# A change to a kernel

A Trainium2 kernel in Tile. Each change is traced through the code before it is run; then its result is given, and at the end why.

## The inputs

From the reference program:

~~~python
D_MODEL = 1024
BATCH = 1
SEQ = 256
DEPTH = 1
MEM_LEN = 256
EPS = 1e-6
M_HEADS = 4
M_DV = D_MODEL // 8
M_DQK = M_DV // 2
M_CONV = 4
M_CHUNK = 64
A_HEADS = 8
A_KV_HEADS = 2
A_DH = 64
WINDOW = 128
A_BLOCK = 128
X_HEADS = 4
X_DH = D_MODEL // X_HEADS
P_HEADS = 8
P_NKEYS = 128
P_EXPERTS = P_NKEYS * P_NKEYS
P_KEY_DIM = 128
P_TOPK = 16
P_TOKEN_BLOCK = 128
IN_SIZES = (M_HEADS * M_DQK, M_HEADS * M_DQK, M_HEADS * M_DV, M_HEADS * M_DV, M_HEADS, M_HEADS,
            A_HEADS * A_DH, A_KV_HEADS * A_DH, A_KV_HEADS * A_DH)
P_IN = sum(IN_SIZES)
MIX_WIDTH = M_HEADS * M_DV + A_HEADS * A_DH
PLE_DIM = 256
GLA_HEADS = 4
GLA_DK = D_MODEL // 8
GLA_DV = D_MODEL // 4
GLA_GATE_RANK = 16
GLA_GATE_TAU = 16.0
GLA_CHUNK = 64
MOBA_HEADS = 8
MOBA_DH = D_MODEL // 8
MOBA_BLOCK = 256
MOBA_TOPK = 3
MOBA_QCHUNK = 32
D_FF = 4 * D_MODEL
N_IN = sum(IN_SPLITS)
_drawn_inputs = setup_inputs
def setup_inputs(seed=0):
    out = dict(first_inputs(seed))
    for name, value in second_inputs(seed + 1).items():
        if name != "x":
            out[name + "_2"] = value
    return out
def setup_inputs(seed=0):
    import zlib
    import numpy as np
    out = dict(_drawn_inputs(seed))
    spreads = {}
    factors = {'g_mix': 3.775,
     'conv_b': 5.956,
     'b_igate': 200.0,
     'g_mhead': 7.543,
     'sinks': 6.415,
     'g_cross': 8.0,
     'g_mem': 8.0,
     'g_ffn': 8.0,
     'w_pq': 3.794,
     'sub_keys1': 3.843,
     'sub_keys2': 3.874,
     'expert_down': 4.24,
     'expert_up': 3.765,
     'g_final': 2.697,
     'norm_mix_2': 3.126,
     'gla_gate_b_2': 7.831,
     'gla_out_norm_2': 7.355,
     'moba_q_norm_2': 8.0,
     'moba_k_norm_2': 8.0,
     'norm_ple_2': 200.0,
     'norm_mlp_2': 8.0,
     'p_2': 6.369,
     'w_ple_gate_2': 8.0,
     'w_ple_2': 6.352}
    for name, (base, spread) in spreads.items():
        noise = np.random.default_rng([zlib.crc32(name.encode()), seed]).standard_normal(out[name].shape)
        drawn = base * np.exp(spread * noise) if base else spread * noise
        out[name] = __import__('jax').numpy.asarray(drawn.astype(out[name].dtype))
    for name, factor in factors.items():
        out[name] = (out[name] * factor).astype(out[name].dtype)
    return out
~~~

## The kernel

This version passes the check below. Parts that the changes do not touch are left out, as marked.

~~~python
from contextlib import ExitStack
import numpy as np
import concourse.bass as bass
import concourse.tile as tile
from concourse import mybir
from concourse._compat import with_exitstack
import concourse._compat as _compat
def _quiet(msg, *args, **kwargs):
    pass
_compat.warn_once_per_call_stack = _quiet
_compat.log.warn_once_per_call_stack = _quiet
FT = mybir.dt.float32
FR = mybir.dt.float32r
I32 = mybir.dt.int32
F16 = mybir.dt.float16
U32 = mybir.dt.uint32
AF = mybir.ActivationFunctionType
OP = mybir.AluOpType
AX = mybir.AxisListType
PSUM = bass.MemoryType.PSUM
EPS = 1e-6
NEG = -1.0e30
COLS = {}
_n = 0
for _name, _w in (("g_mix", 8), ("g_mem", 8), ("g_cross", 8), ("g_ffn", 8), ("g_final", 8), ("norm_mix", 8),
                  ("norm_mlp", 8), ("norm_ple", 8), ("conv_w", 16), ("conv_b", 4), ("gate_b", 4)):
    COLS[_name] = (_n, _n + _w)
    _n += _w
NCOL = _n
ROWS = {}
_n = 0
for _name, _w in (("b_if", 8), ("sinks", 8), ("g_mhead", 512), ("out_norm", 1024), ("k_norm", 128), ("q_norm", 128)):
    ROWS[_name] = (_n, _n + _w)
    _n += _w
NROW = _n
CHUNKS = {}
_n = 0
for _name, _w in (("avg", 3), ("aq", 4), ("mk", 2), ("mq", 2), ("mv", 4), ("mo", 4), ("xk", 8), ("xv", 8),
                  ("wo", 8), ("xq", 8), ("xo", 8), ("pq", 16), ("lr", 1), ("gk", 4), ("gq", 4), ("gv", 8), ("bk", 8),
                  ("bq", 8), ("bv", 8), ("gr", 8), ("ga", 8), ("gb", 8), ("wa", 8), ("wb", 8), ("wo2", 8), ("up", 32),
                  ("dn", 32), ("ple", 2), ("pg", 8)):
    CHUNKS[_name] = (_n, _n + _w)
    _n += _w
NCHUNK = _n
FIRST = ("mv", "aq:3-4", "avg", "aq:0-3", "mk", "mq", "mo", "xk")
SECOND = ("bk", "bq", "lr", "gv:4-8", "gk:0-3", "bv:4-8", "gk:3-4", "gq", "gv:0-4", "bv:0-4", "gr", "ga", "gb")
ORDER = FIRST + ("wo", "xv:0-4", "xq", "xv:4-8", "xo", "pq", "DOWN", "UP") + SECOND + (
    "wb", "wa", "wo2", "up", "dn", "ple", "pg")
GATE = 32768.0
PAUSES = {("norm0", 1): 1, ("mlstm", 12): 1, ("window", 0): 1, ("window", 3): 2, ("norms", 0): 1, ("norms", 2): 1,
          ("along", 1): 2, ("stream", 0): 1, ("stream", 1): -3, ("stream", 2): -2, ("stream", 4): 1, ("stream", 5): 1,
          ("keys", 0): 1, ("keys", 1): 1, ("keys", 2): 3, ("keys", 3): 1, ("keys", 4): 2, ("queries", 1): 3,
          ("gla", 8): 1, ("gla_out", 2): 1}
PLAN = {"mv0": ("AV",), "aq0": ("AG",), "aq1": ("AV",), "mk0": ("AG",), "wo3": ("AV", "AG"), "wo6": ("AG",),
        "down52": ("AV",), "upw0": ("AV", "AG"), "upw122": ("AG",), "bk1": ("AV",),
        "bq3": ("AG", "AG", "AV"), "bq5": ("AG",), "gk0": ("AV", "AV", "AG"), "gk2": ("AV",), "bv1": ("VG", "AG"),
        "wb0": ("AV", "AG"), "wa0": ("AG",), "wa7": ("AG", "AG", "AV"), "wo23": ("AV", "AV", "AG"), "wo26": ("AG",),
        "up0": ("AV",), "up3": ("AG",), "up5": ("AV", "AV", "AG"), "dn21": ("AV", "AG")}
def chunks(s):
    name, _, part = s.partition(":")
    a, b = CHUNKS[name]
    return [(name, i) for i in (range(*map(int, part.split("-"))) if part else range(b - a))]
class Stream:
    def __init__(self, nc, raw, split, order, depth, ahead):
        self.nc, self.raw, self.split = nc, raw, split
        self.order, self.depth, self.ahead = order, depth, ahead
        self.loaded = self.cut = self.taken = 0
        self.raws, self.parts = {}, {}
        self.plan, self.pattern = {}, ()
    @staticmethod
    def halves(c):
        return (slice(0, 512), slice(512, 1024)) if c == 0 else (slice(0, 1024),)
    def load(self, upto):
        while self.loaded < min(upto, len(self.order)):
            t = self.raw.tile([128, 1024], FT, tag="raw", name="raw")
            for o in self.halves(self.loaded):
                self.nc.sync.dma_start(t[:, o], self.order[self.loaded][1][:, o])
            self.raws[self.loaded] = t
            self.loaded += 1
    def cut_upto(self, upto):
        while self.cut < min(upto, len(self.order)):
            self.load(self.cut + self.depth)
            c = self.cut
            raw = self.raws.pop(c)
            hi = self.split.tile([128, 1024], FR, tag="hi", name="hi")
            lo = self.split.tile([128, 1024], FR, tag="lo", name="lo")
            self.pattern = self.plan.get(self.order[c][0], self.pattern)
            first, second = self.pattern[c % len(self.pattern)]
            for o in self.halves(c):
                if first == "V":
                    self.nc.vector.tensor_copy(hi[:, o], raw[:, o])
                else:
                    self.nc.scalar.copy(hi[:, o], raw[:, o])
                (self.nc.vector if second == "V" else self.nc.gpsimd).tensor_tensor(lo[:, o], raw[:, o], hi[:, o],
                                                                                   op=OP.subtract)
            self.parts[c] = (hi, lo)
            self.cut += 1
    def take(self, name, kept=0):
        assert self.order[self.taken][0] == name, (self.order[self.taken][0], name)
        self.cut_upto(self.taken + self.ahead - kept)
        c = self.taken
        self.taken += 1
        return self.parts.pop(c)
class Chains:
    def __init__(self):
        self.out, self.live = set(), {}
        self.gate, self.held = None, []
    def start(self, name, gen, key=None):
        self.live[name] = [gen, 0, -1, key or name]
    def _step(self, name):
        ch = self.live[name]
        try:
            ch[1] = next(ch[0])
            ch[2] += 1
            if isinstance(ch[1], str):
                ch[1] = (ch[1],)
            if not isinstance(ch[1], tuple):
                ch[1] = max(1, ch[1] + PAUSES.get((ch[3], ch[2]), 0))
        except StopIteration:
            del self.live[name]
            self.out.add(name)
    def evac(self, name, fns):
        self.held.append((name, fns))
        self.flush()
        self.tick()
    def flush(self):
        while self.held and self.gate not in self.live:
            name, fns = self.held.pop(0)
            for fn in fns:
                fn()
            self.out.add(name)
    def tick(self):
        for name in list(self.live):
            ch = self.live[name]
            if isinstance(ch[1], tuple):
                if not self.out.issuperset(ch[1]):
                    continue
                ch[1] = PAUSES.get((ch[3], ch[2]), 0) + 1
            if ch[1] > 1:
                ch[1] -= 1
                continue
            self._step(name)
        self.flush()
    def finish(self, name):
        while name in self.live:
            w = self.live[name][1]
            assert not isinstance(w, tuple) or self.out.issuperset(w), (name, w)
            self._step(name)
        self.flush()
@with_exitstack
def block_kernel(ctx, tc, xT, memT, pT, wst, dwn, upw, keysT, gate_w2, cols, rows, out):
    nc = tc.nc
    V, A, G, T = nc.vector, nc.scalar, nc.gpsimd, nc.tensor
    ctx.enter_context(tc.manual_schedule())
    const = ctx.enter_context(tc.tile_pool(name="const", bufs=1))
    rawp = ctx.enter_context(tc.tile_pool(name="rawp", bufs=4))
    splitp = ctx.enter_context(tc.tile_pool(name="splitp", bufs=3))
    resid = ctx.enter_context(tc.tile_pool(name="resid", bufs=1))
# ... lines 159 to 171 left out
    ones = const.tile([128, 128], FT)
    V.memset(ones, 1.0)
    hT = resid.tile([128, 8, 256], FT)
    XH = resid.tile([128, 8, 256], FR)
    XL = resid.tile([128, 8, 256], FR)
    colt = const.tile([128, NCOL], FT)
    nc.scalar.dma_start(colt, cols)
    xv_ = xT.rearrange("(k p) t -> p k t", p=128)
    for i in range(4):
        nc.sync.dma_start(hT[:, 2 * i:2 * i + 2], xv_[:, 2 * i:2 * i + 2])
        ws.load(i + 1)
    jp = const.tile([128, 128], FT)
    G.iota(jp, pattern=[[1, 128]], base=0, channel_multiplier=-1, allow_small_or_imprecise_dtypes=True)
    iota = const.tile([128, 128], FT)
    G.iota(iota, pattern=[[1, 128]], base=0, channel_multiplier=0, allow_small_or_imprecise_dtypes=True)
    iota2 = const.tile([128, 128, 2], F16)
    V.tensor_copy(iota2, iota[:, :, None].to_broadcast([128, 128, 2]))
    ident = const.tile([128, 128], FT)
    V.tensor_scalar(ident, jp, 0.0, None, op0=OP.is_equal)
    gfm = const.tile([128, 8], FT)
    warmed = const.tile([128, 8], FT)
    rn = const.tile([128, 4], FT)
    nwm = const.tile([128, 16], FT)
    nwi = const.tile([128, 16], I32)
    nww = const.tile([128, 16], FT)
    nwh = const.tile([128, 16], FT)
    acc = resid.tile([128, 256], FT)
    Rb = resid.tile([128, 256], FT)
    def col(name, i=0):
        a, _ = COLS[name]
        return colt[:, a + i:a + i + 1]
    def bank(pool, tag, **kw):
        return pool.tile([128, 512], FT, tag=tag, name=tag, bufs={"mm": 5, "at": 3}[tag], **kw)
    def rsqrt(y, a, scale):
        m = nwm[:, 0:a.shape[1]]
        V.tensor_scalar(m, a, scale, EPS, op0=OP.mult, op1=OP.add)
        newton(y, m)
    def newton(y, m):
        n = m.shape[1]
        i, w, h = nwi[:, 0:n], nww[:, 0:n], nwh[:, 0:n]
        V.tensor_scalar(i, m.bitcast(I32), 1, None, op0=OP.logical_shift_right)
        V.tensor_scalar(h, m, -0.5, None, op0=OP.mult)
        V.tensor_scalar(y.bitcast(I32), i, -1.0, float(0x5F3759DF), op0=OP.mult, op1=OP.add)
        cs = [slice(k, k + 1) for k in range(n)] if n <= 2 else [slice(0, n)]
        for _ in range(3):
            if n > 2:
                V.tensor_tensor(w, y, y, op=OP.mult)
            for c in cs:
                if n > 2:
                    V.tensor_tensor(w, w, h, op=OP.mult)
                else:
                    V.scalar_tensor_tensor(w[:, c], y[:, c], h[:, c], y[:, c], op0=OP.mult, op1=OP.mult)
            for c in cs:
                V.scalar_tensor_tensor(y[:, c], w[:, c], 1.5, y[:, c], op0=OP.add, op1=OP.mult)
    def parts(n, src, g, hi, lo):
        A.activation(hi[:, n], src[:, n], AF.Copy, scale=g)
        V.scalar_tensor_tensor(lo[:, n], src[:, n], g, hi[:, n], op0=OP.mult, op1=OP.subtract)
    def prep(n, src, g, hi, lo, sq):
        parts(n, src, g, hi, lo)
        if n == 0:
            A.activation(acc, src[:, n], AF.Square)
        else:
            q = sq.tile([128, 256], FT, tag="sq", name="sq", bufs=2)
            A.activation(q, src[:, n], AF.Square)
            V.tensor_tensor(acc, acc, q, op=OP.add)
    def spread(pool, tag, nat, dst, tmp):
        ps = bank(pool, tag)[:, 0:256]
        for tb in range(2):
            T.matmul(ps[:, tb * 128:tb * 128 + 128], lhsT=ones, rhs=tmp[:, tb], start=True, stop=True)
        A.copy(dst, ps)
    def norm_chain(pool, tag, work, nat, dst, total=None, gap=1):
        yield 0
        total = acc if total is None else total
        ps = bank(pool, tag)
        for tb in range(2):
            T.matmul(ps[:, tb:tb + 1], lhsT=total[:, tb * 128:tb * 128 + 128], rhs=ones[:, 0:1], start=True, stop=True)
        rsqrt(nat, ps[:, 0:2], 1.0 / 1024)
        dg = work.tile([128, 2, 128], FT, tag="dg", name="dg")
        for tb in range(2):
            V.tensor_scalar(dg[:, tb], ident, nat[:, tb:tb + 1], None, op0=OP.mult)
        yield gap
        spread(pool, tag, nat, dst, dg)
    def mm3(ps, wh, wl, xh, xl, start, stop):
        T.matmul(ps, lhsT=wh, rhs=xh, start=start, stop=False)
        T.matmul(ps, lhsT=wh, rhs=xl, start=False, stop=False)
        T.matmul(ps, lhsT=wl, rhs=xh, start=False, stop=stop)
    def unit_T(pool, name, xs, evac, ks=range(8), needs=()):
        for c in needs:
            ch.finish(c)
        wh, wl = ws.take(name)
        ps = bank(pool, "mm")[:, :256]
        for i, kd in enumerate(ks):
            mm3(ps, wh[:, kd * 128:kd * 128 + 128], wl[:, kd * 128:kd * 128 + 128], xs[0][:, kd], xs[1][:, kd],
                i == 0, i == 7)
        ch.evac(name, [lambda: evac(ps)])
    def pair_T(pool, units, xs, at=6):
        took = [(ws.take(name, k), bank(pool, "mm")[:, :256]) for k, (name, _) in enumerate(units)]
        for ks in (range(at), range(at, 8)):
            for (wh, wl), ps in took:
                for kd in ks:
                    mm3(ps, wh[:, kd * 128:kd * 128 + 128], wl[:, kd * 128:kd * 128 + 128], xs[0][:, kd], xs[1][:, kd],
                        kd == 0, kd == 7)
        for (name, evac), (_, ps) in zip(units, took):
            ch.evac(name, [lambda evac=evac, ps=ps: evac(ps)])
    def unit_N(pool, names, xs, evac, n=512, needs=()):
        for c in needs:
            ch.finish(c)
        pss = [bank(pool, "mm")[:, :n] for _ in range(2)]
        per = 1024 // n
        for c, name in enumerate(names):
            wh, wl = ws.take(name)
            for kd in range(c * per, min(c * per + per, 8)):
                k = kd - c * per
                for tb in range(2):
                    xh, xl = (x[:, kd, tb * 128:tb * 128 + 128] for x in xs)
                    h, l = (w[:, k * n:k * n + n] for w in (wh, wl))
                    T.matmul(pss[tb], lhsT=xh, rhs=h, start=kd == 0, stop=False)
                    T.matmul(pss[tb], lhsT=xh, rhs=l, start=False, stop=False)
                    T.matmul(pss[tb], lhsT=xl, rhs=h, start=False, stop=kd == 7)
            if c < len(names) - 1:
                ch.tick()
        ch.evac(names[-1], [lambda tb=tb: evac(tb, pss[tb]) for tb in range(2)])
    def cut(hi, lo, src):
        A.copy(hi, src)
        V.tensor_tensor(lo, src, hi, op=OP.subtract)
    def times(dst):
        return lambda ps: V.tensor_tensor(dst, ps, Rb, op=OP.mult)
    def add_and_prep(n, gname, work):
        def evac(ps):
            V.tensor_tensor(hT[:, n], ps, hT[:, n], op=OP.add)
            prep(n, hT, col(gname, n), XH, XL, work)
        return evac
    xs = (XH, XL)
    with ExitStack() as es:
        wk = es.enter_context(tc.tile_pool(name="wk", bufs=1))
        psA = es.enter_context(tc.tile_pool(name="psA", bufs=4, space=PSUM))
        rowt = wk.tile([128, 528], FT)
        warm = bank(psA, "at")
        for i in range(14):
            T.matmul(warm[:, 0:128], lhsT=ones, rhs=ones, start=True, stop=True)
        A.activation(warmed, ones[:, 0:8], AF.Copy, scale=ones[:, 0:1])
        G.tensor_tensor(gfm, colt[:, COLS["g_final"][0]:COLS["g_final"][1]],
                        colt[:, COLS["norm_mix"][0]:COLS["norm_mix"][1]], op=OP.mult)
        tri = wk.tile([128, 128], FT)
        G.tensor_scalar(tri, jp, 0.0, None, op0=OP.is_ge)
        maskA = wk.tile([128, 384], FT)
        G.tensor_scalar(maskA[:, 0:128], jp, 0.0, NEG, op0=OP.is_gt, op1=OP.mult)
        G.tensor_scalar(maskA[:, 128:256], jp, 0.0, NEG, op0=OP.is_le, op1=OP.mult)
        G.tensor_copy(maskA[:, 256:384], maskA[:, 0:128])
        sel = wk.tile([4, 4, 128], FT)
        G.tensor_copy(sel, ident[0:4, 0:4, None].to_broadcast([4, 4, 128]))
        memt = wk.tile([128, 8, 256], FT, tag="t8", name="memt")
        for i in range(4):
            for n in (2 * i, 2 * i + 1):
                A.activation(XH[:, n], hT[:, n], AF.Copy, scale=col("g_mix", n))
            if i < 3:
                ws.cut_upto(i + 1)
            for n in (2 * i, 2 * i + 1):
                V.scalar_tensor_tensor(XL[:, n], hT[:, n], col("g_mix", n), XH[:, n], op0=OP.mult, op1=OP.subtract)
        rx = rn[:, 0:2]
        def first_norm():
            yield 1
            nc.scalar.dma_start(rowt, bass.AP(tensor=rows.tensor, offset=rows.offset, ap=[[0, 128], [1, 528]]))
            for i in range(4):
                k2 = slice(2 * i, 2 * i + 2)
                A.activation(memt[:, k2], hT[:, k2], AF.Square)
                if i > 0:
                    G.tensor_tensor(memt[:, 0:2], memt[:, 0:2], memt[:, k2], op=OP.add)
            G.tensor_tensor(acc, memt[:, 0], memt[:, 1], op=OP.add)
            yield 2
            yield from norm_chain(psA, "at", wk, rx, Rb)
        ch.start("norm", first_norm(), "norm0")
        memh = wk.tile([128, 8, 256], FR)
        meml = wk.tile([128, 8, 256], FR)
        accm = wk.tile([128, 256], FT)
        Rm = wk.tile([128, 256], FT)
        rm = wk.tile([128, 2], FT)
        def mem_chain():
            yield "mv3"
            nc.sync.dma_start(memt, memT.rearrange("(k p) t -> p k t", p=128))
            yield "avg2"
            for i in range(5):
                if i < 4:
                    for n in (2 * i, 2 * i + 1):
                        parts(n, memt, col("g_mem", n), memh, meml)
                if i > 0:
                    k2 = slice(2 * i - 2, 2 * i)
                    A.activation(memt[:, k2], memt[:, k2], AF.Square)
                    if i > 1:
                        G.tensor_tensor(memt[:, 0:2], memt[:, 0:2], memt[:, k2], op=OP.add)
                yield 1
            G.tensor_tensor(accm, memt[:, 0], memt[:, 1], op=OP.add)
            yield 1
            yield from norm_chain(psA, "at", wk, rm, Rm, total=accm, gap=2)
        ch.start("mem", mem_chain())
        av = wk.tile([128, 2, 128], FT)
        gz = wk.tile([128, 2, 8], FT)
        em = wk.tile([128, 2, 4], FT)
        rs = wk.tile([128, 2, 4], FT)
        m16 = wk.tile([128, 4096], FT, tag="m16", name="m16")
        E, W = (m16[:, o:o + 1536].rearrange("p (h s) -> p h s", h=4) for o in (0, 1536))
        n16 = wk.tile([128, 4116], FT, tag="n16", name="n16")
        cin = n16[:, 0:1036].rearrange("p (b t) -> p b t", b=4)
        num = n16[:, 1036:2068].rearrange("p (a h d) -> p a h d", a=2, h=4)
        gs, hm = (n16[:, o:o + 1024].rearrange("p (a d) -> p a d", a=2) for o in (2068, 3092))
        V.memset(cin[:, :, 0:3], 0.0)
        cv = m16[:, 3072:4096].rearrange("p (b t) -> p b t", b=4)
        v1 = wk.tile([128, 2, 4, 130], FT)
        G.memset(v1[:, :, :, 128:130], 1.0)
        mixh = wk.tile([128, 8, 256], FR, tag="mixh", name="mixh")
        mixl = wk.tile([128, 8, 256], FR, tag="mixl", name="mixl")
        def mlstm():
            yield "avg2"
            zf = gz[:, :, 4:8]
            lf = wk.tile([128, 2, 4], FT)
            tg = wk.tile([128, 2, 4], FT)
            bs = wk.tile([128, 2, 4], FT)
            V.scalar_tensor_tensor(tg, zf, -1.0, zf, op0=OP.mult, op1=OP.min)
            A.activation(tg, tg, AF.Exp)
            A.activation(tg, tg, AF.Ln, bias=1.0)
            V.scalar_tensor_tensor(lf, zf, 0.0, tg, op0=OP.min, op1=OP.subtract)
            yield 2
            bps = bank(psA, "at")
            T.matmul(bps[:, 0:4], lhsT=tri, rhs=lf[:, 0], start=True, stop=True)
            T.matmul(bps[:, 4:8], lhsT=ones, rhs=lf[:, 0], start=True, stop=False)
            T.matmul(bps[:, 4:8], lhsT=tri, rhs=lf[:, 1], start=False, stop=True)
            V.tensor_copy(bs, bps[:, 0:8].rearrange("p (a b) -> p a b", a=2))
            V.tensor_tensor(rs, gz[:, :, 0:4], bs, op=OP.subtract)
            yield 1
            rps = bank(psA, "at")
            for tb in range(2):
                T.transpose(rps[0:4, tb * 128:tb * 128 + 128], rs[:, tb], ident)
            rT = wk.tile([4, 256], FT)
            V.tensor_copy(rT, rps[0:4, 0:256])
            mT = wk.tile([4, 256], FT)
            V.tensor_tensor_scan(mT, rT, rT, 0.0, op0=OP.max, op1=OP.max)
            yield 1
            mps = bank(psA, "at")
            for tb in range(2):
                T.transpose(mps[:, tb * 4:tb * 4 + 4], mT[:, tb * 128:tb * 128 + 128], ident[0:4, 0:4])
            V.tensor_tensor(em, mps[:, 0:8].rearrange("p (a b) -> p a b", a=2), bs, op=OP.add)
            A.activation(em, em, AF.Exp, scale=-1.0)
            for hp in range(2):
                mb = bank(psA, "at")
                for i in range(2):
                    h = 2 * hp + i
                    T.matmul(mb[:, i * 256:i * 256 + 256], lhsT=sel[:, h], rhs=mT, start=True, stop=True)
                for i in range(2):
                    h = 2 * hp + i
                    V.tensor_scalar(E[:, h, 0:256], mb[:, i * 256:i * 256 + 256], rs[:, 0, h:h + 1], 0.0,
                                    op0=OP.subtract, op1=OP.max)
                    V.tensor_scalar(E[:, h, 256:384], mb[:, i * 256 + 128:i * 256 + 256], rs[:, 1, h:h + 1], 0.0,
                                    op0=OP.subtract, op1=OP.max)
                yield 1
            A.activation(E, E, AF.Exp, scale=-1.0)
            for c0 in (0, 256):
                G.affine_select(E[:, :, c0:c0 + 128], E[:, :, c0:c0 + 128], pattern=[[0, 4], [1, 128]],
                                compare_op=OP.is_ge, fill=0.0, base=0, channel_multiplier=-1)
            yield "mk0", "mk1", "mq0", "mq1"
# ... lines 431 to 445 left out
            den = wk.tile([128, 8], FT)
            ssq = wk.tile([128, 8], FT)
            rh = wk.tile([128, 8], FT)
            for tb in range(2):
                for hp in range(2):
# ... lines 451 to 461 left out
                    for i in range(2):
                        h = 2 * hp + i
                        scr = wk.tile([128, 128], FT, tag="scr", name="scr")
# ... lines 465 to 493 left out
        akT = wk.tile([128, 256], FT)
        akn = wk.tile([128, 2, 128], FT)
        aqT = wk.tile([128, 4, 256], FT)
        spans = ((0, 128), (128, 384))
        def window():
            sA = wk.tile([128, 8, 384], FT, tag="t12", name="sA")
            mxA = wk.tile([128, 8, 2], FT)
            esk = wk.tile([128, 8, 2], FT)
            smA = wk.tile([128, 8, 2], FT)
# ... lines 503 to 541 left out
            for b in range(6):
# ... lines 543 to 548 left out
                if 0 < b < 5:
# ... lines 550 to 555 left out
                    o = outs[b - 1] = wk.tile([128, 2, 128], FT, tag="oW", name="oW")
# ... lines 557 to 559 left out
                if b < 4:
                    for h in (b, b + 4):
# ... lines 562 to 564 left out
                        pas[h] = wk.tile([128, 384], FT, tag="pA", name="pA", bufs=2)
                        A.copy(pas[h], tp)
        def ev_avg(tb, ps):
            A.activation(av[:, tb], ps[:, 0:128], AF.Copy, scale=rx[:, tb:tb + 1])
            A.activation(akn[:, tb], ps[:, 136:264], AF.Copy, scale=rx[:, tb:tb + 1])
            V.scalar_tensor_tensor(gz[:, tb], ps[:, 128:136], rx[:, tb:tb + 1], rowt[:, 0:8], op0=OP.mult, op1=OP.add)
        def ev_conv(ps, b):
            V.tensor_tensor(cin[:, b, 3:259], ps, Rb, op=OP.mult)
            c0 = COLS["conv_w"][0] + 4 * b
            V.tensor_scalar(cv[:, b], cin[:, b, 0:256], colt[:, c0:c0 + 1], col("conv_b", b), op0=OP.mult, op1=OP.add)
            for j in range(1, 4):
                V.scalar_tensor_tensor(cv[:, b], cin[:, b, j:j + 256], colt[:, c0 + j:c0 + j + 1], cv[:, b],
                                       op0=OP.mult, op1=OP.add)
        def ev_mo(tb, ps):
            A.activation(gs[:, tb], ps, AF.Sigmoid, scale=rx[:, tb:tb + 1])
            G.tensor_tensor(gs[:, tb], gs[:, tb], rowt[:, 16:528], op=OP.mult)
        ch.start("window", window())
        ch.start("mlstm", mlstm())
        kxh = wk.tile([128, 8, 256], FR)
        kxl = wk.tile([128, 8, 256], FR, tag="t8", name="kxl")
        def split_times(hi, lo, by, eng):
            def evac(ps):
                q = wk.tile([128, 256], FT, tag="sq", name="sq", bufs=2)
                V.tensor_tensor(q, ps, by, op=OP.mult)
                A.copy(hi, q)
                eng.tensor_tensor(lo, q, hi, op=OP.subtract)
            return evac
        vx = wk.tile([128, 2, 2, 1024], FR)
        def unit_first(name, i):
            key = f"{name}{i}"
            if name == "mv":
                unit_N(psA, [f"mv{k}" for k in range(4)], xs,
                       lambda tb, ps: A.activation(v1[:, tb, :, 0:128], ps.rearrange("p (h d) -> p h d", h=4), AF.Copy,
                                                   scale=rx[:, tb:tb + 1]))
            elif name == "mo":
                unit_N(psA, [f"mo{k}" for k in range(4)], xs, ev_mo)
# ... lines 601 to 606 left out
            else:
                unit_T(psA, key, (memh, meml), split_times(kxh[:, i], kxl[:, i], Rm, G), needs=("mem",))
        for s in FIRST:
            for name, i in chunks(s):
                if i == 0 or name not in ("mv", "mo", "avg"):
                    unit_first(name, i)
        for n in range(8):
            unit_T(psA, f"wo{n}", (mixh, mixl), add_and_prep(n, "g_cross", wk), ks=(4, 5, 6, 7, 0, 1, 2, 3),
                   needs=("window", "mlstm"))
        qx = wk.tile([128, 2, 8, 256], FR, tag="n16", name="qx")
        oh = wk.tile([128, 8, 256], FR, tag="mixh", name="oh")
        ol = wk.tile([128, 8, 256], FR, tag="mixl", name="ol")
        P = wk.tile([128, 4, 2, 256], FT, tag="t12", name="P")
        PT = wk.tile([128, 2, 4, 2, 256], FR, tag="m16", name="PT")
        def cross():
            mx = wk.tile([128, 4, 2], FT)
            sm = wk.tile([128, 4, 2], FT)
# ... lines 624 to 650 left out
            for h in range(4):
# ... lines 652 to 658 left out
                cut(oh[:, 2 * h:2 * h + 2], ol[:, 2 * h:2 * h + 2], ps.rearrange("p (a t) -> p a t", a=2))
        ch.start("norm", norm_chain(psA, "at", wk, rn[:, 2:4], Rb), "norm1")
        ch.start("cross", cross())
        def unit_xv(g):
            def ev(tb, ps):
                hi, lo = (vx[:, k, tb, g * 512:g * 512 + 512] for k in range(2))
                A.activation(hi, ps, AF.Copy, scale=rm[:, tb:tb + 1])
                V.scalar_tensor_tensor(lo, ps, rm[:, tb:tb + 1], hi, op0=OP.mult, op1=OP.subtract)
            unit_N(psA, [f"xv{g * 4 + i}" for i in range(4)], (memh, meml), ev)
        unit_xv(0)
        for n in range(8):
            unit_T(psA, f"xq{n}", xs, split_times(qx[:, 0, n], qx[:, 1, n], Rb, V))
        unit_xv(1)
        for n in range(8):
            unit_T(psA, f"xo{n}", (oh, ol), add_and_prep(n, "g_ffn", wk), needs=("cross",))
    with ExitStack() as es:
        big = es.enter_context(tc.tile_pool(name="big", bufs=1))
        eD = es.enter_context(ExitStack())
        psD = eD.enter_context(tc.tile_pool(name="psD", bufs=4, space=PSUM))
        cb = big.tile([128, 128, 256], FT)
        eT = big.tile([128, 2, 256], F16)
        gT = big.tile([128, 2, 256], F16)
# ... lines 681 to 683 left out
        def carve(shape, dt=FT):
            nonlocal base
            n = int(np.prod(shape[1:]))
            ap = flat[:, base:base + n]
            base += n
            if dt is not FT:
                ap = ap.bitcast(dt)
            if len(shape) == 3:
                ap = ap.rearrange("p (a b) -> p a b", a=shape[1])
            elif len(shape) == 4:
                ap = ap.rearrange("p (a b c) -> p a b c", a=shape[1], b=shape[2])
            return ap
# ... lines 696 to 713 left out
        class _Dg:
            @staticmethod
            def tile(*a, **k):
                return dgt
        ch.start("norm", norm_chain(psD, "at", _Dg, rn[:, 0:2], Rb), "norm2")
        pair_T(psD, [(f"pq{n}", times(qh[:, n])) for n in range(2)], xs)
        for n in range(2, 16):
            unit_T(psD, f"pq{n}", xs, times(qh[:, n]))
        def scores(tb, q4):
            ps = bank(psD, "at")
            for i in range(4):
                hh = q4 * 4 + i
                T.matmul(ps[:, i * 128:i * 128 + 128], lhsT=qh[:, hh, tb * 128:tb * 128 + 128], rhs=kt[:, hh % 2],
                         start=True, stop=True)
            return ps
        held = {}
        for n in range(10):
            if n < 8:
                V.scalar_tensor_tensor(xn[:, n], hT[:, n], col("g_ffn", n), Rb, op0=OP.mult, op1=OP.mult)
                A.copy(XH[:, n], xn[:, n])
                held[n] = scores(n // 4, n % 4)
# ... lines 735 to 739 left out
        def top16(vals, idx, src, scratch):
            V.max(vals[:, 0:8], src)
            V.max_index(idx[:, 0:8], vals[:, 0:8], src)
            V.match_replace(scratch, vals[:, 0:8], src, -3.0e38)
            V.max(vals[:, 8:16], scratch)
            V.max_index(idx[:, 8:16], vals[:, 8:16], scratch)
# ... lines 746 to 788 left out
        def hots(t, o, part):
            def of(x):
                return x[:, t:t + 8].rearrange("p (a s) -> p a s", s=2)[:, :, None, :].to_broadcast(pairs)
            keys = iota2[:, None].to_broadcast(pairs)
            if part == 0:
                V.tensor_tensor(o[:, 0], of(eT[:, 0]), keys, op=OP.is_equal)
                V.tensor_tensor(o[:, 1], of(eT[:, 1]), keys, op=OP.is_equal)
            else:
                V.tensor_tensor(o[:, 2], o[:, 1], of(gT[:, 1]), op=OP.mult)
                V.tensor_tensor(o[:, 1], o[:, 1], of(gT[:, 0]), op=OP.mult)
        def gating():
            yield "routing"
            ready = {}
            def make(t, part):
                if part == 0:
                    ready[t] = big.tile([128, 3, 4, 128, 2], F16, tag="hots", name="hots", bufs=2)
                hots(t, ready[t], part)
# ... lines 806 to 827 left out
        def ev_down(ps, j):
            t = front["t"]
            if t < 256:
                A.activation(cb[:, j, t:256], ps[:, t:256], AF.Gelu)
            if t > 0:
                A.activation(ps[:, 0:t], ps[:, 0:t], AF.Gelu)
                V.tensor_tensor(cb[:, j, 0:t], ps[:, 0:t], cb[:, j, 0:t], op=OP.mult)
            front["j"] = j + 1
# ... lines 836 to 841 left out
        def coef(j):
            hi, lo = (big.tile([128, 256], FR, tag="ring", name="ring", bufs=8) for _ in range(2))
            A.activation(hi, cb[:, j], AF.Copy, scale=1.0 / GATE)
            V.scalar_tensor_tensor(lo, cb[:, j], 1.0 / GATE, hi, op0=OP.mult, op1=OP.subtract)
            coefs[j] = hi, lo
        eD.close()
        psB = ctx.enter_context(tc.tile_pool(name="psB", bufs=4, space=PSUM))
# ... lines 849 to 851 left out
        def up(j, w, n):
            o = sums[n // 2][:, (n % 2) * 256:(n % 2) * 256 + 256]
            wh, wl = (x[:, n * 128:n * 128 + 128] for x in w)
            ch, cl = coefs[j]
            T.matmul(o, lhsT=wh, rhs=ch, start=j == 0 and n % 2 == 0, stop=False)
            T.matmul(o, lhsT=wh, rhs=cl, start=False, stop=False)
            T.matmul(o, lhsT=wl, rhs=ch, start=False, stop=j == 127 and n % 2 == 1)
# ... lines 859 to 864 left out
        sq1, sq2 = (flat[:, o:o + 2048].rearrange("p (k t) -> p k t", k=8) for o in (0, 2048))
        def total(i):
            V.tensor_tensor(sq1[:, 0:2], sq1[:, 0:2], sq1[:, 2 * i:2 * i + 2], op=OP.add)
            G.tensor_tensor(sq2[:, 0:2], sq2[:, 0:2], sq2[:, 2 * i:2 * i + 2], op=OP.add)
        def square(i):
            k2 = slice(2 * i, 2 * i + 2)
            A.activation(sq1[:, k2], hT[:, k2], AF.Square)
# ... lines 872 to 890 left out
    with ExitStack() as es:
        wk = es.enter_context(tc.tile_pool(name="wk2", bufs=1))
        psA = psB
        R1 = wk.tile([128, 256], FT)
        rowt = wk.tile([128, 1280], FT)
        w2 = wk.tile([16, 512], FT)
        rr = wk.tile([128, 2], FT)
        m1 = wk.tile([128, 2], FT)
        dg = wk.tile([128, 2, 128], FT, tag="dg", name="dg")
        def norms():
            yield 2
            for n in range(8):
                A.activation(sq2[:, n], hT[:, n], AF.Square, scale=col("g_final", n))
            for i in range(1, 4):
                total(i)
            V.tensor_tensor(sq1[:, 0], sq1[:, 0], sq1[:, 1], op=OP.add)
            G.tensor_tensor(sq2[:, 0], sq2[:, 0], sq2[:, 1], op=OP.add)
# ... lines 908 to 920 left out
            yield 1
        def along():
            yield "norms"
            yield 1
            spread(psA, "at", rr, Rb, dg)
        def stream():
            yield "along"
            yield 2
            r1 = rn[:, 0:2]
# ... lines 930 to 935 left out
            for n in range(8):
                V.scalar_tensor_tensor(hT[:, n], hT[:, n], col("g_final", n), R1, op0=OP.mult, op1=OP.mult)
                if n % 2:
                    yield 1
        ch.gate = "norms"
        ch.start("norms", norms())
        ch.start("along", along())
        ch.start("stream", stream())
        rst = wk.tile([128, 16, 64], FT, tag="t12", name="rst")
        amask = wk.tile([128, 2, 128], U32)
        tq = wk.tile([128, 128], FT)
        kg = wk.tile([128, 128], FT)
        lrT = wk.tile([16, 256], FT)
        gl = wk.tile([128, 4, 4, 256], FT, tag="t16a", name="gl")
        z, B, ex, gkT = gl[:, 0], gl[:, 1], gl[:, 2], gl[:, 3]
        gm = wk.tile([128, 4, 4, 256], FT, tag="t16b", name="gm")
# ... lines 952 to 957 left out
        qn = wk.tile([128, 2, 1024], FT, tag="t8a", name="qn")
        q2 = wk.tile([128, 4, 128], FT)
        og = wk.tile([128, 2, 2, 1024], FT, tag="t16d", name="og")
        on, gr = og[:, 0], og[:, 1]
        rA = wk.tile([128, 8], FT)
        ssq = wk.tile([128, 8], FT)
        kn = wk.tile([128, 2, 1024], FT, tag="t8b", name="kn")
        qk = wk.tile([128, 2, 8, 256], FT, tag="t16c", name="qk")
        qT, kT = qk[:, 0], qk[:, 1]
        ssk = wk.tile([128, 16], FT)
        rk = wk.tile([128, 16], FT)
        rq = wk.tile([128, 16], FT)
        state = {}
        def gla():
# ... lines 972 to 992 left out
            dec = wk.tile([128, 4, 4], FT)
# ... lines 994 to 1015 left out
            S = wk.tile([128, 4, 256], FT, tag="t12", name="S")
# ... lines 1017 to 1034 left out
            for h in range(4):
# ... lines 1036 to 1041 left out
                for tb in range(2):
                    scr = wk.tile([128, 256], FT, tag="scr", name="scr")
# ... lines 1044 to 1046 left out
            rsqrt(rA, ssq, 1.0 / 256)
        def keys():
            yield "bk3", "bk7"
            V.tensor_tensor(kg, rowt[:, 1024:1152], rowt[:, 1152:1280], op=OP.mult)
            rsqrt(rk, ssk, 1.0 / 128)
            for q in range(4):
                for h in (2 * q, 2 * q + 1):
                    for tb in range(2):
                        kk = kn[:, tb, h * 128:h * 128 + 128]
                        V.scalar_tensor_tensor(kk, kk, rk[:, tb * 8 + h:tb * 8 + h + 1], kg, op0=OP.mult, op1=OP.mult)
                yield 1
                turn(kT, kn, q)
        dmask = wk.tile([128, 128], FT)
        def setup():
            yield "norms"
            yield 1
            nc.scalar.dma_start(w2, gate_w2)
            nc.scalar.dma_start(rowt, bass.AP(tensor=rows.tensor, offset=rows.offset + 528, ap=[[0, 128], [1, 1280]]))
            G.memset(rst, 1.0)
            G.memset(rst[:, :, 0:1], 0.0)
            G.memset(aT, 0.0)
            V.tensor_scalar(tq, jp, 0.0, None, op0=OP.is_ge)
            V.tensor_copy(amask, tq[:, None, :].to_broadcast([128, 2, 128]))
            V.tensor_scalar(dmask, jp, 0.0, NEG, op0=OP.is_gt, op1=OP.mult)
        ssp = wk.tile([128, 16], FT)
        def squares_of(dst, src, tb, g):
            for h in range(4 * g, 4 * g + 4):
                x = src[:, tb, h * 128:h * 128 + 128]
                scr = wk.tile([128, 256], FT, tag="scr2", name="scr2")
                V.scalar_tensor_tensor(scr[:, 0:128], x, 1.0, x, op0=OP.mult, op1=OP.mult,
                                       accum_out=dst[:, tb * 8 + h:tb * 8 + h + 1])
        def turn(dst, src, q):
            ps = bank(psA, "at")
            for i in range(2):
                for tb in range(2):
                    h = 2 * q + i
                    T.transpose(ps[:, i * 256 + tb * 128:i * 256 + tb * 128 + 128], src[:, tb, h * 128:h * 128 + 128],
                                ident)
            A.copy(dst[:, 2 * q:2 * q + 2], ps.rearrange("p (a t) -> p a t", a=2))
        def queries():
            for q in range(4):
                if q % 2 == 0:
                    yield f"bq{3 + 2 * q}"
                yield 1
                turn(qT, qn, q)
            rsqrt(rq, ssp, 1.0 / 128)
            V.tensor_scalar(rq, rq, 128.0 ** -0.5, None, op0=OP.mult)
        sB = wk.tile([128, 8, 384], FT, name="sB")
        mxB = wk.tile([128, 8, 2], FT)
        smB = wk.tile([128, 8, 2], FT)
        def scores():
            yield "queries"
            yield "keys"
            for h in range(9):
                if h < 8:
                    bias = wk.tile([128, 256], FT, tag="bias", name="bias", bufs=2)
# ... lines 1103 to 1121 left out
        def moba():
# ... lines 1123 to 1125 left out
            oB = wk.tile([128, 2, 8, 256], FR, tag="t16a", name="oB")
            state["oB"] = oB
            pbs = {}
            for h in range(9):
# ... lines 1130 to 1139 left out
                if h < 8:
# ... lines 1141 to 1144 left out
                    pbs[h] = wk.tile([128, 384], FT, tag="pB", name="pB", bufs=2)
                    A.copy(pbs[h], tp)
                    yield 1
        def gla_out():
            yield "gr3", "gr7"
            yield "gla"
            oA = wk.tile([128, 2, 8, 256], FR, tag="t16b", name="oA")
            state["oA"] = oA
            for h in range(4):
# ... lines 1154 to 1163 left out
                cut(oA[:, 0, 2 * h:2 * h + 2], oA[:, 1, 2 * h:2 * h + 2], ps.rearrange("p (a t) -> p a t", a=2))
        def nat(dst, g):
            return lambda tb, ps: A.activation(dst[:, tb, g * 512:g * 512 + 512], ps, AF.Copy, scale=rr[:, tb:tb + 1])
        def ev_heads(tb, ps, g, dst, sums):
            A.activation(dst[:, tb, g * 512:g * 512 + 512], ps, AF.Copy, scale=rr[:, tb:tb + 1])
            squares_of(sums, dst, tb, g)
        def ev_gr(tb, ps, g):
            r = gr[:, tb, g * 512:g * 512 + 512]
            A.activation(r, ps, AF.Silu, scale=rr[:, tb:tb + 1])
            G.tensor_tensor(r, r, rowt[:, g * 512:g * 512 + 512], op=OP.mult)
        for gen in (setup, gla, keys, queries, scores, moba, gla_out):
            ch.start(gen.__name__, gen())
        def ev_gate(ps, dst):
            V.tensor_tensor(dst, ps, Rb, op=OP.mult)
            A.activation(dst, dst, AF.Sigmoid)
        def late(name, after, tag, shape):
            if name not in state:
                ch.finish(after)
                state[name] = wk.tile(shape, FT, tag=tag, name=name)
            return state[name]
        for s in SECOND:
            for name, i in chunks(s):
                key, g = f"{name}{i}", i // 4
                if name in ("bk", "bq", "bv", "gv", "gr"):
# ... lines 1188 to 1195 left out
                    elif name == "gv":
                        ev = nat(late("gv", "queries", "t8a", [128, 2, 1024]), g)
                    else:
                        ev = nat(late("bv", "keys", "t8b", [128, 2, 1024]), g)
                    unit_N(psA, [f"{name}{i + k}" for k in range(4)], xs, ev)
                    continue
                ch.finish("along")
                if name == "lr":
                    ev = lambda ps: V.tensor_tensor(lrT, ps[0:16], Rb[0:16], op=OP.mult)
                elif name in ("gk", "gq"):
                    ev = times((gkT if name == "gk" else qd)[:, i])
# ... lines 1207 to 1214 left out
        for n in range(8):
            unit_T(psA, f"wb{n}", (oB[:, 0], oB[:, 1]),
                   lambda ps, n=n: V.tensor_tensor(sgb[:, n], ps, sgb[:, n], op=OP.mult))
        ch.finish("gla_out")
        oA = state["oA"]
        def ev_wa(ps, n):
            V.tensor_tensor(sga[:, n], ps, sga[:, n], op=OP.mult)
            V.tensor_tensor(sga[:, n], sga[:, n], sgb[:, n], op=OP.add)
            A.copy(XH[:, n], sga[:, n])
            V.tensor_tensor(XL[:, n], sga[:, n], XH[:, n], op=OP.subtract)
        for n in range(8):
            unit_T(psA, f"wa{n}", (oA[:, 0], oA[:, 1]), lambda ps, n=n: ev_wa(ps, n))
        ch.finish("stream")
        ch.gate = "norm"
        YH, YL = XH, XL
        MH = wk.tile([128, 8, 256], FR, tag="t8a", name="MH")
        ML = wk.tile([128, 8, 256], FR, tag="t8b", name="ML")
        def ev_wo2(ps, n):
            V.tensor_tensor(hT[:, n], ps, hT[:, n], op=OP.add)
            prep(n, hT, col("norm_mlp", n), MH, ML, wk)
# ... lines 1235 to 1237 left out
        u = [wk.tile([128, 2, 8, 256], FR, tag=t, name="u") for t in ("t16a", "t16b", "t16c", "t16d")]
        def ev_up(ps, n):
            r = wk.tile([128, 256], FT, tag="r", name="r", bufs=3)
            s_ = wk.tile([128, 256], FT, tag="s", name="s", bufs=2)
            hi, lo = u[n // 8][:, 0, n % 8], u[n // 8][:, 1, n % 8]
            V.scalar_tensor_tensor(r, ps, 0.0, Rb, op0=OP.max, op1=OP.mult)
            A.activation(hi, r, AF.Square)
            V.tensor_tensor(s_, r, r, op=OP.mult)
            G.tensor_tensor(lo, s_, hi, op=OP.subtract)
        ch.start("norm", norm_chain(psA, "at", wk, rn[:, 0:2], Rb), "norm3")
        pair_T(psA, [(f"up{n}", lambda ps, n=n: ev_up(ps, n)) for n in range(2)], (MH, ML))
        for n in range(2, 32):
            unit_T(psA, f"up{n}", (MH, ML), lambda ps, n=n: ev_up(ps, n))
        pc = wk.tile([128, 4, 256], FR, tag="t8b", name="pc")
        ph, pl, pt = pc[:, 0:2], pc[:, 2:4], sB[:, 0:2, 0:256]
        nc.scalar.dma_start(pt, pT.rearrange("(k p) t -> p k t", p=128))
        pw = wk.tile([128, 8, 256], FT, tag="t8a", name="pw")
        for n in range(8):
# ... lines 1256 to 1263 left out
            if n == 4:
                cut(ph, pl, pt)
        ch.start("norm", norm_chain(psA, "at", wk, rn[:, 0:2], Rb), "norm4")
        for c in range(2):
            wh, wl = ws.take(f"ple{c}")
# ... lines 1269 to 1276 left out
        def ev_pg(ps, n):
            r = wk.tile([128, 256], FT, tag="r", name="r", bufs=3)
            for o in (slice(0, 256),) if n < 7 else (slice(0, 128), slice(128, 256)):
                V.tensor_tensor(r[:, o], ps[:, o], Rb[:, o], op=OP.mult)
                A.activation(r[:, o], r[:, o], AF.Sigmoid)
            for o in (slice(0, 256),) if n < 7 else (slice(0, 128), slice(128, 256)):
                V.tensor_tensor(r[:, o], r[:, o], pw[:, n, o], op=OP.mult)
                V.tensor_tensor(hT[:, n, o], hT[:, n, o], r[:, o], op=OP.add)
                nc.sync.dma_start(outv[:, n, o], hT[:, n, o])
# ... lines 1286 to 1290 left out
    def put(name, a):
        lo, hi = CHUNKS[name]
        chunks[lo:hi] = a.reshape(hi - lo, 128, 1024)
    def t(w):
        k, n = w.shape
        return w.reshape(k // 1024, 8, 128, n // 128, 128).transpose(3, 0, 2, 1, 4)
    def n(w, width=512):
        per = 1024 // width
        return w.reshape(8 // per, per, 128, w.shape[1] // width, width).transpose(3, 0, 2, 1, 4)
# ... lines 1300 to 1336 left out
    def col(name, a):
        lo, hi = COLS[name]
        cols[:, lo:hi] = a
# ... lines 1340 to 1349 left out
    def c(a):
        return np.ascontiguousarray(a)
# ... lines 1352 to 1363 left out
def kernel(**inputs):
    import concourse.bacc as _bacc
    from concourse.bass_utils import run_bass_kernel_spmd as _run
    nc = _bacc.Bacc("TRN2", target_bir_lowering=False, num_devices=1, dynamic_dma_scratch_size=1024)
    arrays, args = {}, []
    for name, a in _pack({k: np.asarray(v) for k, v in inputs.items()}).items():
        arrays[f"in_{name}"] = a
        args.append(nc.dram_tensor(f"in_{name}", a.shape, mybir.dt.from_np(a.dtype), kind="ExternalInput").ap())
    args.append(nc.dram_tensor("out_0", (1024, 256), FT, kind="ExternalOutput").ap())
# ... lines 1373 to 1377 left out
~~~

## The check

Each version is built for the chip and then run in the instruction-level simulator with its race detector on. The run must end, and the outputs must be finite and agree with the reference within bounds. A version can fail by a data race, a semaphore race, a deadlock, NaN or inf, wrong values, a read of memory that it has not written, or a refusal by the build. The simulator fills memory that was never written with NaN and refuses most reads of bytes that still belong to an earlier tile. Tile gives a tile its slot at its first write; tiles of one tag take their slots in the order in which the code first writes them, while other ready work may be reordered; a deadlock over slots is found when the kernel is built. The race detector takes semaphore waits and drains, with what follows from them, as order. Queue order serves between TensorE's matmuls and transposes, except in the row-tile case below; on another engine it does not order a compute instruction's write after an earlier compute instruction's read, whatever the distance. It also counts as data races, when nothing orders them, two engines on one PSUM bank and 32-partition quadrant, reads included; two matmuls from different row tiles of one tiling mode into one bank and quadrant; and two Pool instructions in which different Q7 cores both read or both write the same 16 partitions, the cores being counted from each operand's start partition. A wait on an engine's compute instruction covers its earlier compute instructions. Most reads of SBUF or PSUM bytes last written under another tensor's name are refused, padding included.

## Change 1, to the kernel above

~~~diff
--- before.py
+++ after.py
@@ -47,10 +47,10 @@
 ORDER = FIRST + ("wo", "xv:0-4", "xq", "xv:4-8", "xo", "pq", "DOWN", "UP") + SECOND + (
     "wb", "wa", "wo2", "up", "dn", "ple", "pg")
 GATE = 32768.0
-PAUSES = {("norm0", 1): 1, ("mlstm", 12): 1, ("window", 0): 1, ("window", 3): 2, ("norms", 0): 1, ("norms", 2): 1,
-          ("along", 1): 2, ("stream", 0): 1, ("stream", 1): -3, ("stream", 2): -2, ("stream", 4): 1, ("stream", 5): 1,
-          ("keys", 0): 1, ("keys", 1): 1, ("keys", 2): 3, ("keys", 3): 1, ("keys", 4): 2, ("queries", 1): 3,
-          ("gla", 8): 1, ("gla_out", 2): 1}
+PAUSES = {("norm0", 1): 1, ("mlstm", 2): 1, ("mlstm", 3): 2, ("mlstm", 12): 1, ("window", 0): 1, ("window", 3): 2, ("norms", 0): 1, ("norms", 2): 1,
+          ("along", 1): 4, ("stream", 0): 1, ("stream", 1): -3, ("stream", 2): -2, ("stream", 4): 1, ("stream", 5): 1,
+          ("keys", 0): 1, ("keys", 1): 2, ("keys", 2): 3, ("keys", 3): 1, ("keys", 4): 2, ("queries", 1): 3,
+          ("gla", 1): 2, ("gla", 8): 1, ("gla_out", 2): 1}
 PLAN = {"mv0": ("AV",), "aq0": ("AG",), "aq1": ("AV",), "mk0": ("AG",), "wo3": ("AV", "AG"), "wo6": ("AG",),
         "down52": ("AV",), "upw0": ("AV", "AG"), "upw122": ("AG",), "bk1": ("AV",),
         "bq3": ("AG", "AG", "AV"), "bq5": ("AG",), "gk0": ("AV", "AV", "AG"), "gk2": ("AV",), "bv1": ("VG", "AG"),
@@ -239,7 +239,7 @@
         for tb in range(2):
             T.matmul(ps[:, tb * 128:tb * 128 + 128], lhsT=ones, rhs=tmp[:, tb], start=True, stop=True)
         A.copy(dst, ps)
-    def norm_chain(pool, tag, work, nat, dst, total=None, gap=1):
+    def norm_chain(pool, tag, work, nat, dst, total=None, gap=3):
         yield 0
         total = acc if total is None else total
         ps = bank(pool, tag)
@@ -339,7 +339,7 @@
                     G.tensor_tensor(memt[:, 0:2], memt[:, 0:2], memt[:, k2], op=OP.add)
             G.tensor_tensor(acc, memt[:, 0], memt[:, 1], op=OP.add)
             yield 2
-            yield from norm_chain(psA, "at", wk, rx, Rb)
+            yield from norm_chain(psA, "at", wk, rx, Rb, gap=2)
         ch.start("norm", first_norm(), "norm0")
         memh = wk.tile([128, 8, 256], FR)
         meml = wk.tile([128, 8, 256], FR)
@@ -362,7 +362,7 @@
                 yield 1
             G.tensor_tensor(accm, memt[:, 0], memt[:, 1], op=OP.add)
             yield 1
-            yield from norm_chain(psA, "at", wk, rm, Rm, total=accm, gap=2)
+            yield from norm_chain(psA, "at", wk, rm, Rm, total=accm, gap=4)
         ch.start("mem", mem_chain())
         av = wk.tile([128, 2, 128], FT)
         gz = wk.tile([128, 2, 8], FT)
~~~

### Trace

1. Hunks in order.
- `PAUSES`: adds `("mlstm", 2): 1`, `("mlstm", 3): 2` and `("gla", 1): 2`. It raises `("along", 1)` from 2 to 4 and `("keys", 1)` from 1 to 2. Only emission times of chain steps move.
- `norm_chain` default `gap` goes from 1 to 3. This reaches norm1, norm2, norm3 and norm4: the tag `dg` (or `dgt`), one "at" bank, `Rb`, and how long "mm" banks wait in `held`.
- `first_norm` passes `gap=2` (was 1): `rx`, `Rb`, `dg`.
- `mem_chain` passes `gap=4` (was 2): `rm`, `Rm`, `dg`.
No tile, shape, engine or operand changes.

2. Tick arithmetic. `_step` stores the yielded count, at least 1, and `tick` does `if ch[1] > 1: ch[1] -= 1; continue`. A stored k therefore means a step k ticks later. `evac` appends, flushes, ticks, and `tick` flushes again at its end. A held evacuation keeps its PSUM bank, and `bank` gives "mm" five buffers. A sixth bank written before the flush would wait for a release emitted later, which is a slot deadlock at build if that release depends on work queued behind the write. Each gap must be counted against five.

3. norm0. Where `ch` is made is left out. `mv` evacuates at tick 4 and reads `rx`, which is only written at tick 6, so the passing code must start with the gate on "norm".
- Tick 1: `yield 1`. Tick 2: squares, `yield 2` plus pause 1 gives 3. Tick 5: `yield 0`, stored as 1. Tick 6: matmuls, `rsqrt`, `dg`, gap 2. Tick 8: `spread` and the end. The old end was tick 7.
- `mv` takes 2 banks and ticks 1 to 4. `aq:3-4` is one unit, taken as a `unit_T` because its lines are left out: 1 bank, tick 5. `avg` has three chunks: 2 banks, ticks 6, 7 and, in `evac`, 8.
Held banks before tick 8: 2 + 1 + 2 = 5. At tick 8 "norm" leaves `live`, and the closing `self.flush()` emits all the evacuations before aq0 asks for a bank. It fits with none spare.

4. Do the dependents survive the shift? `mv3` and `avg2` enter `out` at the end of tick 8, so `mem` issues its DMA into `memt` at tick 9 and `mlstm` starts at tick 9. The first norm's reads of `memt` were emitted at tick 2, so Tile sees them before the overwrite.

5. mem with gap 4. Parts and squares run in ticks 10 to 14, `accm` at 15, `yield 0` at 16, matmuls and `dg` at 17, spread due at 21. Units: aq0-2 are ticks 9-11, mk 12-13, mq 14-15, mo 16-19. xk0 then has `needs=("mem",)`, and `finish` runs the spread at once. The stored value is an integer there, so the assertion holds. `Rm` is written before `split_times` reads it. `kxl` shares tag t8 with `memt`, and its first write is in xk0's evacuation, after the last read of `memt`. The tag `dg` has one buffer: norm0's last read is at tick 8, mem's write at 17.

6. mlstm pauses. Index 0 is "avg2", index 1 `yield 2`, index 2 follows `rs`, index 3 follows `mT`. Steps now fall at ticks 9, 11 (`rs`), 13 (`mT`), 16 (`em`, hp 0), 17, 18. Each PSUM bank in those steps is read within its own step, so no "at" bank is carried across the longer yields. The rest waits for mk/mq, evacuated by tick 15, and `needs=("window", "mlstm")` drains it before wo0. The later body is partly left out; its yielded names must already be out for `finish`, and mo3 is evacuated at tick 19.

7. norm1, gap 3. Tick 1 `yield 0`, tick 2 matmuls, tick 5 spread. `unit_xv(0)` holds 2 banks at tick 4, xq0 the third at tick 5, then the flush. Three of five. xq0's read of `Rb` is behind the gate.

8. norm2. `pair_T` takes 2 banks. Evacuating pq0 gives tick 1, pq1 tick 2 (matmuls, `dgt`, stored 3). pq2 takes bank 3 (tick 3, count 2), pq3 bank 4 (tick 4, count 1), pq4 bank 5 (tick 5: spread, flush). Would pq5 want a sixth? Only after that flush. Between the write and read of `dgt` only weight cuts and matmuls are emitted; the carve offsets advance with `base += n`.

9. norm3. `ch.gate = "norm"` is set before, and wo2 evacuates at once as no "norm" is live. The same count holds: up0 and up1 at ticks 1 and 2, up2, up3, up4 at 3, 4, 5. Five banks, flushed at tick 5. `r` and `s` are allocated inside the evacuation, not while held.

10. norm4. The body of the `ple` loop and the start of pg are left out in part. With no tick in ple, pg0 to pg4 fill exactly five banks and tick 5 flushes; direct ticks there only shorten this. Were ple's results themselves held through `ch.evac`, the count could pass five, but `pw` needs no `Rb` on the printed lines. This stays the least certain place.

11. along, pause 4. After "norms" it stores 1, steps, then stores 1 + 4 = 5. `Rb` comes two ticks later. Its printed users in this section follow `ch.finish("along")` in the SECOND loop; bk and bq scale by `rr`. `stream` yields "along" first, so the read of `dg` in `spread(psA, "at", rr, Rb, dg)` is still emitted before stream's steps. By then bk and bq have given 16 ticks and "norms" must be out.

12. keys and gla. `kn` (t8b) gives way to `bv`, guarded by `late("bv", "keys", ...)`, which finishes keys whatever the pause; its waits, bk3 and bk7, are out. `gla` at index 1 runs two ticks later. `oA` (t16b) is behind `yield "gla"`. `oB` takes t16a from `gl`, and moba's opening waits are left out, so that order cannot be checked here.

13. Cross-engine order. With emission still producer before consumer, Tile generates the waits. VectorE and TensorE bank sharing between successive tiles of a slot is ordered by the release of the evacuated tile, and two live tiles have separate banks.

14. Weighing. No printed place exceeds five held "mm" banks, and no read moves before its write. The riskiest are norm0, norm2 and norm3 at exactly five, closed by the second `self.flush()` in `tick`. Hidden ple, moba and gla lines leave some doubt. The forecast is a pass.

Verdict before the run: it passes the check (chance of passing: 85 in 100).

### Result

The version passed the check. It also gave the right result on a Trainium2 chip.

## Why change 1 passed

A near version deadlocked:

~~~text
DeadlockException: Deadlock detected!
Tile mm_403 (needed by I-404, InstMatmult from kernel.py::255) is waiting for a slot of tag 'mm' (without tag= or offset=, a tile's tag is its name) of pool 'psA' (bufs=5); all of that tag's slots are held by mm_195, mm_196, mm_282, mm_307, mm_308.
Tile raw_482 (needed by I-483, InstDMACopy from kernel.py::77) is waiting for a slot of tag 'raw' (without tag= or offset=, a tile's tag is its name) of pool 'rawp' (bufs=4); all of that tag's slots are held by raw_355, raw_379, raw_397, raw_442.
If the tiles on a line above must be live at the same time, raise bufs= for their tag or give some of them another tag.
[cut]
~~~

From that version to this one:

~~~diff
--- before.py
+++ after.py
@@ -48,8 +48,8 @@
     "wb", "wa", "wo2", "up", "dn", "ple", "pg")
 GATE = 32768.0
-PAUSES = {("norm0", 1): 1, ("mlstm", 12): 1, ("window", 0): 1, ("window", 3): 2, ("norms", 0): 1, ("norms", 2): 1,
+PAUSES = {("norm0", 1): 1, ("mlstm", 2): 1, ("mlstm", 3): 2, ("mlstm", 12): 1, ("window", 0): 1, ("window", 3): 2, ("norms", 0): 1, ("norms", 2): 1,
           ("along", 1): 4, ("stream", 0): 1, ("stream", 1): -3, ("stream", 2): -2, ("stream", 4): 1, ("stream", 5): 1,
-          ("keys", 0): 1, ("keys", 1): 1, ("keys", 2): 3, ("keys", 3): 1, ("keys", 4): 2, ("queries", 1): 3,
-          ("gla", 8): 1, ("gla_out", 2): 1}
+          ("keys", 0): 1, ("keys", 1): 2, ("keys", 2): 3, ("keys", 3): 1, ("keys", 4): 2, ("queries", 1): 3,
+          ("gla", 1): 2, ("gla", 8): 1, ("gla_out", 2): 1}
 PLAN = {"mv0": ("AV",), "aq0": ("AG",), "aq1": ("AV",), "mk0": ("AG",), "wo3": ("AV", "AG"), "wo6": ("AG",),
         "down52": ("AV",), "upw0": ("AV", "AG"), "upw122": ("AG",), "bk1": ("AV",),
@@ -340,5 +340,5 @@
             G.tensor_tensor(acc, memt[:, 0], memt[:, 1], op=OP.add)
             yield 2
-            yield from norm_chain(psA, "at", wk, rx, Rb)
+            yield from norm_chain(psA, "at", wk, rx, Rb, gap=2)
         ch.start("norm", first_norm(), "norm0")
         memh = wk.tile([128, 8, 256], FR)
~~~

The deciding place is the first norm, where all five "mm" buffers of `psA` fill before anything is evacuated. `mv` takes two banks, `aq:3-4` one and `avg` two. Their evacuations sit in `held` while "norm" is live. Counting ticks, mv uses 1 to 4, aq 5 and avg 6 to 8.

In `first_norm`, `yield 2` plus its pause puts `yield 0` at tick 5 and the matmuls at 6. With `gap=2`, `spread` runs at tick 8. That is the tick inside avg's `ch.evac`, and its closing `self.flush()` emits the evacuations before `aq0` asks for a bank.

The near version calls `norm_chain(psA, "at", wk, rx, Rb)` without the argument. With the default 3 its spread falls at tick 9, which only `aq0`'s own evacuation would reach, and `aq0` must first write a sixth bank. The message lists five holders: mm_195 and mm_196, likely mv; mm_282, likely aq3; mm_307 and mm_308, likely avg. mm_403 waits, likely aq0. The raw_482 line most likely follows from that stall.

The deciding rule, five buffers and evacuations that wait for work queued behind the sixth bank's write, comes from the code (`bufs={"mm": 5, ...}`, `flush`, `manual_schedule`) and fits the message. The other gap-3 chains reach at most five on printed lines.

The trace in hindsight. Step 3 decided it: it counted 2 + 1 + 2 banks and the flush at tick 8, "with none spare", exactly the five holders the near version printed. One loose detail: step 1 names "one "at" bank". `norm_chain` and `spread` each call `bank`, so a chain allocates two; only the one in `spread` comes after the gap, and neither is carried across it. The tick counts of steps 5 to 9 recount correctly. Step 3 rested on a left-out line for the starting gate and for `aq:3-4` as one unit; the message's five names support both. Step 10 (the `ple` body), step 11 (`norms`) and step 12 (moba's waits) also rested on unprinted lines. The pass settles that none of them deadlocks or breaks the result here.

To carry over. When a change lengthens a delay that holds back PSUM evacuations, count the banks taken until the tick that releases them, for every chain that inherits the new default. Compare the peak with the tag's buffer count, since one extra tick can ask for a bank that only a later instruction frees.
